# A change to a kernel

A Trainium2 kernel in Tile. Each change is traced through the code before it is run; then its result is given, and at the end why.

## The inputs

From the reference program:

~~~python
D_MODEL = 1024
BATCH = 1
SEQ = 256
DEPTH = 2
GRID_W = 64
CTX_LEN = 256
HEAD_DIM = 64
DIFF_HEADS = 4
DIFF_V_DIM = 2 * HEAD_DIM
WIN_Q_HEADS = 8
WIN_KV_HEADS = 2
WINDOW = 128
WIN_BLOCK = 128
Q_BLOCK = 128
ROPE_BASE = 10000.0
DIFF_QK_W = DIFF_HEADS * 2 * HEAD_DIM
DIFF_VW = DIFF_HEADS * DIFF_V_DIM
WIN_Q_W = WIN_Q_HEADS * HEAD_DIM
WIN_KV_W = WIN_KV_HEADS * HEAD_DIM
Q_W = DIFF_QK_W + WIN_Q_W
KV_W = DIFF_QK_W + DIFF_VW + 2 * WIN_KV_W
ATTN_PROJ_W = Q_W + KV_W
MIX_W = DIFF_VW + WIN_Q_W
HYENA_ORDER = 2
SHORT_CONV = 3
FILTER_EMB = 33
FILTER_HID = 64
FILTER_OUT_SCALE = 0.05
DECAY_TARGET = 1e-2
FAST_DECAY_PCT = 0.3
SLOW_DECAY_PCT = 1.5
N_EXPERTS = 16
N_GROUPS = 4
EXPERTS_PER_GROUP = N_EXPERTS // N_GROUPS
TOP_K = 2
EXPERT_FF = 1024
MOE_BLOCK = 128
LN_EPS = 1e-5
DEEPNORM_ALPHA = (2 * DEPTH) ** 0.25
DEEPNORM_BETA = (8 * DEPTH) ** -0.25
NEG_INF = -1e30
kernel_name = 'hybrid_diffattn_wingqa_hyena_groupmoe'
~~~

The reference program's inputs, by name, type and shape:

~~~text
x: float32 [1, 256, 1024]
c: float32 [1, 1024]
ctx: float32 [1, 256, 1024]
c_ctx: float32 [1024]
mod_w: float32 [2, 1024, 6144]
mod_b: float32 [2, 6144]
ln_g: float32 [2, 2, 1024]
ln_b: float32 [2, 2, 1024]
attn_w_in: float32 [1, 1024, 2304]
attn_lambda: float32 [1, 4, 64]
attn_subln_g: float32 [1, 128]
attn_sink: float32 [1, 8]
attn_w_out: float32 [1, 1024, 1024]
hy_w_in: float32 [1, 1024, 3072]
hy_conv_w: float32 [1, 3, 3072]
hy_conv_b: float32 [1, 3072]
hy_ffn_w_in: float32 [1, 33, 64]
hy_ffn_w_hid: float32 [1, 2, 64, 64]
hy_ffn_b: float32 [1, 3, 64]
hy_sin_freq: float32 [1, 3, 64]
hy_ffn_w_out: float32 [1, 64, 4096]
hy_skip: float32 [1, 2, 1024]
hy_w_out: float32 [1, 1024, 1024]
router_w: float32 [1024, 16]
router_bias: float32 [16]
exp_w_gate: float32 [2, 16, 1024, 1024]
exp_w_up: float32 [2, 16, 1024, 1024]
exp_w_down: float32 [2, 16, 1024, 1024]
~~~

## The kernel

This version passes the check below. Parts that the changes do not touch are left out, as marked.

~~~python
import math
from contextlib import ExitStack
import concourse.bass as bass
import concourse.tile as tile
from concourse import mybir
F32 = mybir.dt.float32
F32R = mybir.dt.float32r
BF16 = mybir.dt.bfloat16
I32 = mybir.dt.int32
AF = mybir.ActivationFunctionType
ALU = mybir.AluOpType
AX = mybir.AxisListType
ET = mybir.EngineType
PSUM = bass.MemoryType.PSUM
DRAM = bass.MemoryType.DRAM
N, D, NE, FF = 256, 1024, 16, 1024
KC = D // 128
ALPHA = 4 ** 0.25
EPS = 1e-5
LAM_INIT = 0.8 - 0.6 * math.exp(0.0)
NEG = -1e30
BIG = 1e30
PAD = -3e38
RING = 12
MORE = [4, 5]
DENSE = 2
ORDER = [2, 3, 4, 5, 6, 7, 8, 9, 10, 11, 12, 13]
# ... lines 28 to 39 stand in the diff
IOTAS = [32, 64]
MAGIC = 12582912.0
C_HI = 6.28125
C_LO = 2 * math.pi - 6.28125
PI_F = 3.1415925
OI = 0
OIO = 128
OKEY = OIO + 128 * len(IOTAS)
OI16 = OKEY + 16
OCAP = OI16 + 16
BKEEP = OCAP + 16
# ... lines 51 to 54 left out
def emit(tc, I, O):
# ... lines 56 to 58 left out
    with es:
        cp = es.enter_context(tc.tile_pool(name="cp", bufs=1))
        ring = es.enter_context(tc.tile_pool(name="ring", bufs=RING))
        accp = es.enter_context(tc.tile_pool(name="accp", bufs=1, space=PSUM))
# ... lines 63 to 66 left out
        def abank(i=None):
            if i is None:
                i = bturn[0]
                bturn[0] = (i + 1) % 6
            return accp.tile([128, 512], F32, name=f"acc{i}", tag=f"acc{i}")
# ... lines 72 to 77 left out
        slots = {"turn": RING - 1, "more": 0}
# ... lines 79 to 98 left out
        def load(src, shape, slot=None):
# ... lines 100 to 134 left out
        xs = cp.tile([128, 2, D], F32, name="xs")
        rw = cp.tile([128, KC, NE], F32, name="rw")
        rb = cp.tile([128, NE], F32, name="rb")
# ... lines 138 to 150 left out
        def setup(ip):
# ... lines 152 to 155 left out
            act.dma_start(out=xs, in_=I["x"].rearrange("o (t p) d -> p (o t) d", p=128))
# ... lines 157 to 174 left out
            pool.dma_start(out=rb, in_=I["router_bias"][None, :].to_broadcast([128, NE]))
# ... lines 176 to 204 left out
        def mod_vec(l, v):
# ... lines 206 to 220 left out
            def done():
                if v % 2 == 0:
                    sums[l] = abank()
# ... lines 224 to 231 left out
        def mod_fin(l, s, bank):
            mr = md.tile([128, 512], F32, name="mr", tag="mr")
            evac(mr, bank, "v")
# ... lines 235 to 254 left out
        def mod_first():
            for h in range(2):
                bank = abank()
                for i in range(4):
# ... lines 259 to 262 left out
                    for k in range(2):
                        for v in range(2):
                            j = 2 * k + v
                            pe.matmul(bank[32 * j:32 * j + 32, :], cz[:, 2 * i + k, :], w[:, k, v], start=(i == 0), stop=(i == 3),
                                      tile_position=(0, 32 * j))
                mr = md.tile([128, 512], F32, name="mr", tag="mr")
                evac(mr, bank, "v")
# ... lines 270 to 287 left out
        def ln_stats(r, e=0):
            st = sm.tile([128, 2, 6], F32, name="st")
            for hf in range(2):
                dve.bn_stats(st[:, hf, :], r[:, 512 * hf:512 * hf + 512])
# ... lines 292 to 298 left out
        def ln_core(r, xn, e=0, halves=1):
            mv, rs = ln_stats(r, e)
            w_ = D // halves
            for h in range(halves):
                s_ = slice(w_ * h, w_ * h + w_)
                dve.tensor_scalar(out=xn[:, s_], in0=r[:, s_], scalar1=mv[:, 0:1], scalar2=rs, op0=ALU.subtract, op1=ALU.mult)
        def transpose_affine(dstT, xn, sc, sh, t, bank=mbank):
            for c0 in range(0, KC, 4):
                tb = bank()
# ... lines 308 to 316 left out
            return a_.ins, d_.ins
# ... lines 318 to 325 left out
        def stage_h2():
            return hp.tile([128, 2, D], F32, name="h2", tag="h2")
        def mixer_tail(l, stage, mixT, wout, R):
            g1b = mod_bc(stage, l, 0, "g1b", sp)
            early = expert_loads(l, 0, most=MORE[l], new=True)
# ... lines 331 to 333 left out
            h2 = stage_h2()
            lg = abank()
            rws = stage.tile([128, KC, 32], F32, name="rws", tag="rws")
            dve.memset(rws, 0.0)
            dve.tensor_tensor(out=rws[:, :, 0:16], in0=rw, in1=ca[:, :, None].to_broadcast([128, KC, NE]), op=ALU.mult)
# ... lines 339 to 343 left out
            def project(t, banks, kh):
                for kc, hf in kh:
                    m = pe.matmul(banks[hf], mixT[:, kc, 128 * t:128 * t + 128], wout[kc // 2][:, kc % 2, 512 * hf:512 * hf + 512],
                                  start=(kc == 0), stop=(kc == KC - 1))
                return m.ins
            def normalize(t, banks):
                r = rr_[t]
                for hf in range(2):
                    s_ = slice(512 * hf, 512 * hf + 512)
                    dve.tensor_tensor(out=r[:, s_], in0=banks[hf], in1=g1b[:, s_], op=ALU.mult)
                    dve.scalar_tensor_tensor(out=r[:, s_], in0=xs[:, t, s_], scalar=ALPHA, in1=r[:, s_],
                                             op0=ALU.mult, op1=ALU.add)
                ln_core(r, h2[:, t, :], halves=2)
            def logits(t, engs):
                for c0 in range(0, KC, 4):
                    tb = mbank()
                    for dc in range(c0, c0 + 4):
                        pe.transpose(tb[:, 128 * (dc - c0):128 * (dc - c0) + 128], h2[:, t, 128 * dc:128 * dc + 128], ident)
# ... lines 362 to 370 left out
            prj = [[abank(), abank()] for _ in range(2)]
            project(0, prj[0], [(kc, hf) for kc in range(KC) for hf in range(2)])
            normalize(0, prj[0])
            m = project(1, prj[1], [(kc, hf) for hf in range(2) for kc in range(KC)])
            with tc.issue_after(m):
# ... lines 376 to 380 left out
            first = expert_loads(l, 0, have=early)
# ... lines 382 to 391 left out
            R["h2T"] = xnT
# ... lines 393 to 434 left out
            ws = rp.tile([128, 2], F32, name="r_ws", tag="r_ws", bufs=1)
            dve.scalar_tensor_tensor(out=R["sort"][:, 0], in0=rk[:, 32:48], scalar=16.0, in1=keyc, op0=ALU.mult, op1=ALU.add)
            dve.tensor_tensor(out=R["rank"], in0=rk[:, 0:32].rearrange("p (t e) -> p t e", t=2), in1=off, op=ALU.add)
            def weights():
                for t in range(2):
                    dve.scalar_tensor_tensor(out=sc[:, t, :], in0=e_[:, t, :], scalar=rsum[:, t:t + 1], in1=M[:, t, :], op0=ALU.mult, op1=ALU.mult)
                dve.tensor_reduce(out=ws, in_=sc, axis=AX.X, op=ALU.add)
                dve.reciprocal(ws, ws)
                dve.tensor_tensor(out=R["wt"], in0=sc, in1=ws[:, :, None].to_broadcast([128, 2, 16]), op=ALU.mult)
            def permute(mp):
                key, key2, srt = (R["sort"][:, i] for i in range(3))
# ... lines 446 to 448 left out
                ki = R["ints"][:, 2]
                dve.tensor_copy(ki, srt)
                dve.tensor_scalar(out=R["ints"][:, 0], in0=ki, scalar1=4, scalar2=511, op0=ALU.arith_shift_right, op1=ALU.bitwise_and)
                dve.tensor_scalar(out=R["ints"][:, 1], in0=ki, scalar1=15, scalar2=15, op0=ALU.bitwise_and, op1=ALU.bitwise_xor)
                dve.tensor_copy(key, R["ints"][:, 0])
                dve.tensor_tensor(out=key2, in0=key, in1=capc, op=ALU.is_gt)
                dve.tensor_reduce(out=key[:, 0:1], in_=key2, axis=AX.X, op=ALU.max)
                dve.tensor_copy(R["ints"][:, 3], key2)
                dve.tensor_copy(R["ints"][:, 2], key)
                dve.tensor_scalar(out=key2, in0=R["ints"][:, 0], scalar1=key[:, 0:1], scalar2=None, op0=ALU.add)
                dve.tensor_copy(R["ints"][:, 4], key2)
                big, Q = (mp.tile([128, 512], F32, name="s_B", tag=f"{t_}", bufs=1)[:, :n_] for t_, n_ in (("ac", 512), ("yb", 256)))
                big = big.rearrange("p (a b c) -> p a b c", a=2, b=16)
                Q = Q.rearrange("p (b c) -> p b c", b=16)
                num = mp.tile([128, 16], F32, name="s_num", tag="s_num", bufs=1)
                dve.tensor_copy(num, R["ints"][:, 1])
                dve.tensor_tensor(out=Q, in0=num[:, :, None].to_broadcast([128, 16, 16]), in1=i16[:, None, :].to_broadcast([128, 16, 16]),
                                  op=ALU.is_equal)
                for nm in ("rank", "wt"):
                    dve.tensor_tensor(out=big, in0=R[nm][:, :, None, :].to_broadcast([128, 2, 16, 16]),
                                      in1=Q[:, None].to_broadcast([128, 2, 16, 16]), op=ALU.mult)
                    dve.tensor_reduce(out=R[nm + "P"], in_=big, axis=AX.X, op=ALU.add)
            R["permute"], R["weights"] = permute, weights
            return h2, first
        def expert_of(l, nm, idx):
            return I[nm][l, idx] if isinstance(idx, int) else I[nm][l, bass.ds(idx, 1)].rearrange("o k f -> (o k) f")
        def expert_loads(l, idx, have=(), most=12, new=False):
            def src(nm, i):
                return expert_of(l, nm, idx)[256 * i:256 * i + 256, :].rearrange("(k p) f -> p k f", p=128)
            order = [(nm, i) for i in range(4) for nm in ("exp_w_gate", "exp_w_up")] + [("exp_w_down", i) for i in range(4)]
            ts = list(have)
            for nm, i in order[len(ts):]:
                ts.append(load(src(nm, i), [2, 1024], slot=len(ts) if new else None))
                if len(ts) == most:
                    break
            return ts
        class Expert:
            def __init__(self, mp, S, tab, h2, mod, g2):
                self.S, self.G, self.nn, self.mp, self.tab, self.h2, self.g2 = S, 128 // S, D * S // 128, mp, tab, h2, g2
                self.nb, self.mod = self.nn // 128, mod
                self.bank, self.mis = [abank(i) for i in range(6)], [mbank(i) for i in range(2)]
            def t(self, shape, name, bufs=1):
                return self.mp.tile(shape, F32, name=name, tag=name, bufs=bufs)
            def pick(self, between=None):
                S, nn = self.S, self.nn
                rank, wt = self.tab
                Pu, self.Pw = self.t([128, 2, 64], "Pu"), self.t([128, 2, 128], "Pw", 2)
                for t in range(2):
                    dve.tensor_scalar(out=Pu[:, t, 0:S], in0=iot[S][:, 0:S], scalar1=rank[:, t], scalar2=None, op0=ALU.is_equal)
                if between:
                    between()
                gb = self.mis[0]
                for t in range(2):
                    for j in range(self.G):
                        pe.matmul(gb[S * j:S * j + S, 0:nn], Pu[:, t, 0:S], self.h2[:, t, nn * j:nn * j + nn],
                                  start=(t == 0), stop=(t == 1), tile_position=(0, S * j))
                for t in range(2):
                    dve.tensor_scalar(out=self.Pw[:, t, :], in0=iot[S], scalar1=rank[:, t], scalar2=wt[:, t],
                                      op0=ALU.is_equal, op1=ALU.mult)
                self.xg = self.t([128, 512], "xg")
                evac(self.xg[:, 0:nn], gb[:, 0:nn], "a")
            def turn_in(self):
                S, nn, nb = self.S, self.nn, self.nb
                tb = self.mis[1]
                for b in range(nb):
                    pe.transpose(tb[:, 128 * b:128 * b + 128], self.xg[:, 128 * b:128 * b + 128], ident)
                self.xe = self.t([128, 512], "xe")[:, 0:KC * S].rearrange("p (k s) -> p k s", s=S)
                v = self.xe.rearrange("p (j b) s -> p b j s", b=nb)
                sc, sh = (m.rearrange("p (j b) -> p b j", b=nb)[:, :, :, None].to_broadcast([128, nb, self.G, S]) for m in self.mod)
                dve.tensor_tensor(out=v, in0=tb[:, 0:nn].rearrange("p (b j s) -> p b j s", b=nb, s=S), in1=sc, op=ALU.mult)
                return dve.tensor_tensor(out=v, in0=v, in1=sh, op=ALU.add).ins
            def weights_in(self):
                tb = self.mis[0]
                for t in range(2):
                    pe.transpose(tb[:, 128 * t:128 * t + 128], self.Pw[:, t, :], ident)
                self.PT = self.t([128, N], "PT", 2)
                evac(self.PT, tb[:, 0:N], "v")
            def up(self):
                S, nn, A = self.S, self.nn, self.bank[0:2]
                for kc in range(KC):
                    for m in range(2):
                        w = self.w[kc // 2 * 2 + m][:, kc % 2, :]
                        for j in range(self.G):
                            pe.matmul(A[m][S * j:S * j + S, 0:nn], self.xe[:, kc, :], w[:, nn * j:nn * j + nn],
                                      tile_position=(0, S * j), start=(kc == 0), stop=(kc == KC - 1))
                self.ac = self.t([128, 512], "ac")[:, 0:nn]
                act.activation(self.ac, A[0][:, 0:nn], AF.Silu)
                dve.tensor_tensor(out=self.ac, in0=self.ac, in1=A[1][:, 0:nn], op=ALU.mult)
            def turn_mid(self):
                nb, tb = self.nb, self.bank[0]
                for b in range(nb):
                    pe.transpose(tb[:, 128 * b:128 * b + 128], self.ac[:, 128 * b:128 * b + 128], ident)
                self.aT = self.t([128, 4, 128], "aT")
                evac(self.aT[:, 0:nb], tb[:, 0:self.nn].rearrange("p (a b) -> p a b", b=128), "a")
            def down(self):
                S, G, nn, nb, y = self.S, self.G, self.nn, self.nb, self.bank[2]
                for kc in range(KC):
                    w = self.w[8 + kc // 2][:, kc % 2, :]
                    lhs = self.aT[:, kc % nb, S * (kc // nb):S * (kc // nb) + S]
                    for q in range(G):
                        pe.matmul(y[S * q:S * q + S, 0:nn], lhs, w[:, nn * q:nn * q + nn], tile_position=(0, S * q),
                                  start=(kc == 0), stop=(kc == KC - 1))
                self.yb = self.t([128, 512], "yb")
                g2b, g2r = self.g2
                if S == 32:
                    dve.tensor_tensor(out=self.yb[:, 0:nn], in0=y[:, 0:nn], in1=g2r, op=ALU.mult)
                else:
                    for q in range(G):
                        r = slice(S * q, S * q + S)
                        dve.tensor_tensor(out=self.yb[r, 0:nn], in0=y[r, 0:nn], in1=g2b[r, nn * q:nn * q + nn], op=ALU.mult)
            def back(self):
                S, G, nn = self.S, self.G, self.nn
                ob = [self.bank[i] for i in (4, 5, 3, 2)]
                for t in range(2):
                    for q in range(G):
                        r = slice(S * q, S * q + S)
                        o = ob[q][:, nn * t:nn * t + nn] if S == 32 else ob[2 * t + q]
                        pe.matmul(o, self.PT[r, 128 * t:128 * t + 128], self.yb[r, 0:nn], start=True, stop=True, tile_position=(S * q, 0))
                for q in range(4):
                    if S == 32:
                        x_, o = xs[:, :, nn * q:nn * q + nn], ob[q].rearrange("p (t n) -> p t n", t=2)
                    else:
                        x_, o = xs[:, q // 2, nn * (q % 2):nn * (q % 2) + nn], ob[q]
                    dve.tensor_tensor(out=x_, in0=x_, in1=o, op=ALU.add)
        def dense_loads(l, ix, half, down):
            if down:
                w = expert_of(l, "exp_w_down", ix)
                return [load(w[512 * half + 256 * i:512 * half + 256 * i + 256, :].rearrange("(k p) f -> p k f", p=128), [2, 1024]) for i in range(2)]
            ws = [expert_of(l, nm, ix) for nm in ("exp_w_gate", "exp_w_up")]
            return [[load(w[512 * i:512 * i + 512, 512 * half:512 * half + 512].rearrange("(k p) f -> p k f", p=128), [4, 512]) for i in range(2)]
                    for w in ws]
        def dense_up(mp, bank, ws, h2T):
            hid = mp.tile([128, 4, N], F32, name="hid", tag="hid", bufs=1)
            for fb in range(4):
                b = bank[4 + fb % 2]
                for m in range(2):
                    for kc in range(KC):
                        pe.matmul(b[:, N * m:N * m + N], ws[m][kc // 4][:, kc % 4, 128 * fb:128 * fb + 128], h2T[:, kc, :],
                                  start=(kc == 0), stop=(kc == KC - 1))
                act.activation(hid[:, fb, :], b[:, 0:N], AF.Silu)
                dve.tensor_tensor(out=hid[:, fb, :], in0=hid[:, fb, :], in1=b[:, N:2 * N], op=ALU.mult)
            return hid
        def dense_down(mp, bank, ws, hid, wt, g2b):
            for hf in range(2):
                s_ = slice(512 * hf, 512 * hf + 512)
                for t in range(2):
                    b = bank[4 + t]
                    for fb in range(4):
                        pe.matmul(b, hid[:, fb, 128 * t:128 * t + 128], ws[fb // 2][:, fb % 2, s_], start=(fb == 0), stop=(fb == 3))
                    o = mp.tile([128, 512], F32, name="do", tag="do", bufs=2)
                    dve.scalar_tensor_tensor(out=o, in0=b, scalar=wt[:, t], in1=g2b[:, s_], op0=ALU.mult, op1=ALU.mult)
                    dve.tensor_tensor(out=xs[:, t, s_], in0=xs[:, t, s_], in1=o, op=ALU.add)
        ENG = [ET.PE, ET.Activation, ET.DVE, ET.Pool, ET.SP]
        def moe(l, h2, R, first, filler):
            with tc.tile_pool(name=f"mp{l}", bufs=2, reuse_waits="tile") as mp:
                g2b = mod_bc(mp, l, 1, "g2b", pool)
                g2r = mp.tile([128, 256], F32, name="g2r", tag="g2r", bufs=1)
                for q in range(4):
                    pool.dma_start(out=g2r[32 * q:32 * q + 32, :], in_=mdram[l, 1].rearrange("a b -> (a b)")[None, 256 * q:256 * q + 256].to_broadcast([32, 256]))
                h2T, ints = R["h2T"], R["ints"]
                def place(p):
                    return p if p < 2 else ORDER[p - 2] + 2
                def expert(p):
                    i = place(p)
                    tab = (R["rank"][:, :, 0:1], R["wt"][:, :, 0:1]) if p == 0 else (R["rankP"][:, :, i:i + 1], R["wtP"][:, :, i:i + 1])
                    return Expert(mp, SLOTS[i], tab, h2, (fold[:, l, 0], fold[:, l, 1]), (g2b, g2r))
                def number(row, i, engines, top):
                    return nc.values_load(ints[0:1, row, i:i + 1], engines=engines, min_val=0, max_val=top)
                lng = row_bc(mp, I["ln_g"][l, 0:1, :], "hid", pool)
                lnb = [mp.tile([128, 512], F32, name="do", tag="do", bufs=2) for _ in range(2)]
                for hf in range(2):
                    pool.dma_start(out=lnb[hf], in_=I["ln_b"][l, 0:1, 512 * hf:512 * hf + 512].to_broadcast([128, 512]))
                E = expert(0)
                E.pick(R["weights"])
# ... lines 623 to 665 stand in the diff
                        E.w = expert_loads(l, number(1, place(p), [ET.SP], NE - 1))
                        E.pick()
                        E.turn_in()
                        E.up()
                        E.weights_in()
                        E.turn_mid()
                        E.down()
                        E.back()
                        if p + 1 < NPOS:
                            rare(p + 1)
                        else:
                            with tc.If(number(2, 0, ENG, 1) > 0):
                                beyond()
                def beyond():
                    cap = mp.tile([128, 16], F32, name="cap", tag="cap", bufs=1)
                    dve.tensor_copy(cap, capc)
                    bank = [abank(i) for i in range(6)]
                    with tc.For_i(0, NE):
                        with tc.If(number(3, 0, ENG, 1) > 0):
                            ix = number(1, 0, [ET.SP], NE - 1)
                            wl = mp.tile([128, 2, 1], F32, name="wl", tag="wl", bufs=1)
                            for t in range(2):
                                dve.scalar_tensor_tensor(out=wl[:, t, :], in0=R["rankP"][:, t, 0:1], scalar=cap[:, 0:1], in1=R["wtP"][:, t, 0:1],
                                                         op0=ALU.is_ge, op1=ALU.mult)
                            for half in range(2):
                                hd = dense_up(mp, bank, dense_loads(l, ix, half, 0), h2T)
                                dense_down(mp, bank, dense_loads(l, ix, half, 1), hd, wl, g2b)
                        mv_ = mp.tile([128, 6, 16], F32, name="mv_", tag="mv_", bufs=1)
                        ni = mp.tile([128, 5, 16], I32, name="ni", tag="ni", bufs=1)
                        dve.tensor_copy(ni, ints)
                        dve.tensor_copy(ints[:, :, 0:15], ni[:, :, 1:16])
                        for i, nm in enumerate(("rankP", "wtP")):
                            dve.tensor_copy(mv_[:, 2 * i:2 * i + 2], R[nm])
# ... lines 699 to 705 stand in the diff
                        ln_core(xs[:, t, :], xs[:, t, :], 1)
        hp = es.enter_context(tc.tile_pool(name="hp", bufs=1))
        def hm(shape, nm):
            return hp.tile(shape, F32, name=nm, tag="h2")
        rp = es.enter_context(tc.tile_pool(name="rp", bufs=1))
        def routing_tables():
            r = {nm: rp.tile([128, 2, 16], F32, name=nm, tag=nm, bufs=2) for nm in ("rank", "wt", "rankP", "wtP")}
            r["sort"] = rp.tile([128, 3, 16], F32, name="sort", tag="sort")
            r["ints"] = rp.tile([128, 5, 16], I32, name="ints", tag="ints", bufs=2)
            return r
        R = routing_tables()
        mixT = hm([128, KC, N], "mixT")
        with tc.tile_pool(name="s0", bufs=1) as s0:
# ... lines 719 to 725 left out
            for dc in range(KC):
                tb = mbank()
                for t in range(4):
                    src = xs[:, t, :] if t < 2 else ctx3[:, t - 2, :]
# ... lines 730 to 732 left out
            for h in mod_first():
                dcs = slice(4 * h, 4 * h + 4)
# ... lines 735 to 747 left out
            def tmp(nm="tmp"):
# ... lines 749 to 760 left out
            def proj(c0, width, toks, fin):
                st = {}
                def piece(t):
# ... lines 764 to 768 left out
                    bank = abank()
                    for kc in range(KC):
                        pe.matmul(bank[:, 0:width], hT[:, kc, 128 * t:128 * t + 128], st["w"][kc // per][:, kc % per, :],
                                  start=(kc == 0), stop=(kc == KC - 1))
                    fin(t, bank)
                return [lambda t=t: piece(t) for t in toks]
            def fin_ka(t, bank):
                o = tmp()
                if t < 2:
                    do_rope(o.rearrange("p (h g d) -> p h g d", d=64, g=2), bank.rearrange("p (h g d) -> p h g d", d=64, g=2), t, 8)
                else:
                    evac(o, bank, "a")
# ... lines 781 to 784 left out
            def fin_q(dst, pair):
                def fin(t, bank):
                    o = s0.tile([128, 4, 3, 64], F32, name="zq", tag="zq")
                    pool.memset(o[:, :, 1, :], 0.0)
                    do_rope(o[:, :, 0::2, :], pair(bank), t, 8)
                    for half in range(2):
                        tb = mbank()
                        for b in range(4):
                            src = o[:, b].rearrange("p c d -> p (c d)")[:, 64 * half:64 * half + 128]
                            pe.transpose(tb[:, 128 * b:128 * b + 128], src, ident)
                        evac(dst(half)[:, :, 128 * t:128 * t + 128], tb.rearrange("p (a b) -> p a b", a=4), "a")
# ... lines 796 to 798 left out
            def fin_va(t, bank):
                evac(va[:, t, :], bank, "a")
            def fin_kw(t, bank):
                o = tmp()[:, 0:128]
                v4 = lambda x_: x_.rearrange("p (a g d) -> p a g d", g=2, d=64)
                if t < 2:
                    do_rope(v4(o), v4(bank[:, 0:128]), t, 2)
                else:
                    evac(o, bank[:, 0:128], "a")
# ... lines 808 to 810 left out
                evac(vw[:, t, :], bank[:, 128:256], "a")
# ... lines 812 to 819 left out
            def diff_scores(h, qc):
                mx = sm.tile([128, 2], F32, name="mx")
                sums = sm.tile([128, 2], F32, name="sums")
                bk = [abank(), abank()]
# ... lines 824 to 844 left out
            def win_scores(hp_, qc):
# ... lines 846 to 848 left out
                bk = [abank(), abank()]
# ... lines 850 to 893 left out
            kb = [abank() for _ in range(4)]
# ... lines 895 to 943 left out
        if True:
            wo = out_weights(I["attn_w_out"][0])
            rmore = more_ring(0)
            with tc.tile_pool(name="s0b", bufs=1, reuse_waits="tile") as s0b:
                h2, first = mixer_tail(0, s0b, mixT, wo, R)
# ... lines 949 to 951 left out
        def filt_mlp():
# ... lines 953 to 966 left out
            hid = zT
            kdim = 33
            for a in range(3):
                b = mbank()
                w = hfi if a == 0 else hfh[:, a - 1, :]
                pe.matmul(b[0:64, 0:N], w, hid[0:kdim, :], start=True, stop=True)
# ... lines 973 to 982 left out
                hid, kdim = h, 64
# ... lines 984 to 987 left out
            fl_state["hs"] = hs
        def spec_loads(o, q):
            c0 = FQ * q
            fwo = fp.tile([128, FQ], F32, name="fwo", tag="fwo")
            fov = I["hy_ffn_w_out"][0].rearrange("k (a o c) -> a k o c", a=2, o=2)
            for a in range(2):
                pool.dma_start(out=fwo[64 * a:64 * a + 64, :], in_=fov[a, :, o, c0:c0 + FQ])
            if o == 0:
                fl_state["dec"] = fp.tile([128, 2, FQ], F32, name="dec", tag="dec")
                pool.dma_start(out=fl_state["dec"], in_=I["cst_decay"][:, c0:c0 + FQ].rearrange("(t p) c -> p t c", p=128))
            skr = fp.tile([1, FQ], F32, name="skr", tag="skr")
            pool.dma_start(out=skr, in_=I["hy_skip"][:, o, c0:c0 + FQ])
            fl_state["in"] = fwo, fl_state["dec"], skr
        def filt_spec(o, q):
            hs, FF = fl_state["hs"], fl_state["FF"]
            c0 = FQ * q
            fwo, dec, skr = fl_state["in"]
            PM = fp.tile([128, 2, 2, FQ], F32, name="PM", tag="PM")
            for t in range(2):
                b = abank()
                for a in range(2):
                    pe.matmul(b[:, FQ * a:FQ * a + FQ], hs[:, a, 128 * t:128 * t + 128], fwo, start=True, stop=True)
                dve.tensor_tensor(out=PM[:, t], in0=b[:, 0:2 * FQ].rearrange("p (a c) -> p a c", a=2),
                                  in1=dec[:, t, None, :].to_broadcast([128, 2, FQ]), op=ALU.mult)
            dve.tensor_tensor(out=PM[0:1, 0, 0, :], in0=PM[0:1, 0, 0, :], in1=skr, op=ALU.add)
            sg = fp.tile([128, 4, FQ], F32, name="stg", tag="stg")
            for c in range(4):
                b = abank()
                for t in range(2):
                    pe.matmul(b[:, 0:FQ], FF[:, t, c, :], PM[:, t, c % 2, :], start=(t == 0), stop=(t == 1))
                evac(sg[:, c, :], b[:, 0:FQ], "v")
            pool.dma_start(out=spec[o, :, :, c0:c0 + FQ].rearrange("j p c -> p j c"), in_=sg)
        oq = [(o, q) for q in range(D // FQ) for o in range(2)]
        def filler(p):
            if p == 0:
                filt_mlp()
                spec_loads(*oq[0])
            for i in [i for i, p_ in enumerate(FILL) if p_ == p]:
                filt_spec(*oq[i])
                if i + 1 < len(oq):
                    spec_loads(*oq[i + 1])
        def win_tile(s, i, slot=None):
            return load(wi[512 * i:512 * i + 512, 512 * s:512 * s + 512].rearrange("(k p) n -> p k n", p=128), [4, 512], slot=slot)
# ... lines 1031 to 1037 stand in the diff
            hTh = hm([128, KC, N], "hTh")
            with tc.tile_pool(name="s1a", bufs=1) as sa:
                x1T = sa.tile([128, 2, D], F32, name="x1T")
                vT = sa.tile([128, 2, D], F32, name="vT")
                scr = {nm: sa.tile([128, 2, 512], F32, name=nm) for nm in ("ed", "su", "ms", "md")}
                hT = sa.tile([128, KC, N], F32, name="hT1", tag="hT1")
# ... lines 1044 to 1050 stand in the diff
                    wsp[s] = [[wtile().rearrange("p (k n) -> p k n", k=4) for _ in range(2)] for w in ws]
                    for i in range(2):
                        for k in range(0, 4, 2):
                            split(ws[i][:, k:k + 2], wsp[s][i][1][:, k:k + 2], wsp[s][i][0][:, k:k + 2], pool if (i, k) in WPOOL[s] else dve)
                win_loads(0)
                for t in range(2):
                    last = transpose_affine(hT, xs, fold1[:, 0], fold1[:, 1], t, abank if t else mbank)
                with tc.issue_after(last[0]), tc.issue_after(last[1]):
                    for t in range(2):
                        split(hT[:, :, 128 * t:128 * t + 128], hTh[:, :, 128 * t:128 * t + 128], hTl[:, :, 128 * t:128 * t + 128])
                    win_loads(1)
                gb = sa.tile([128, 2, D], F32, name="gb", tag="Y", bufs=2)
                for a, nm in enumerate(("ln_g", "ln_b")):
                    pool.dma_start(out=gb[:, a], in_=I[nm][0, 1:2, :].to_broadcast([128, D]))
# ... lines 1065 to 1069 left out
                def win(s):
                    for cc in range(4):
                        ch = 4 * s + cc
                        b = abank()
# ... lines 1074 to 1080 left out
                        act.activation(u, b[:, 0:N], AF.Identity, bias=ccol[:, 72 + ch:73 + ch], scale=ccol[:, 24 + ch:25 + ch])
                        dve.scalar_tensor_tensor(out=u[:, 1:N], in0=b[:, 0:N - 1], scalar=ccol[:, ch:ch + 1], in1=u[:, 1:N],
                                                 op0=ALU.mult, op1=ALU.add)
                        dve.scalar_tensor_tensor(out=u[:, 0:N - 1], in0=b[:, 1:N], scalar=ccol[:, 48 + ch:49 + ch], in1=u[:, 0:N - 1],
                                                 op0=ALU.mult, op1=ALU.add)
                        if s < 4:
                            tb = mbank()
                            for t in range(2):
                                pe.transpose(tb[:, 128 * t:128 * t + 128], u[:, t::2], ident)
                            dst = vT if s < 2 else x1T
                            c1 = 128 * (ch % 8)
# ... lines 1092 to 1097 stand in the diff
                    for c in range(2):
                        be, bg = abank(), abank()
                        pe.matmul(be, FW[:, c, :], src[:, 0, s_], start=True, stop=True)
                        pe.matmul(bg, FW[:, 2 + c, :], src[:, 1, s_], start=True, stop=True)
                        act.activation(ed[:, c], be, AF.Copy)
                        dve.tensor_tensor(out=su[:, c], in0=bg, in1=ed[:, c], op=ALU.add)
                        dve.tensor_tensor(out=ed[:, c], in0=ed[:, c], in1=bg, op=ALU.subtract)
                    prods = []
                    eng = dve
                    for nm, v, H in (("ms", su, sp_[0]), ("md", ed, sp_[1])):
                        sh = [128, 2, 512]
                        m = scr[nm]
                        eng.tensor_tensor(out=m, in0=v, in1=H[:, 0:1, s_].to_broadcast(sh), op=ALU.mult)
                        eng.tensor_tensor(out=v, in0=v, in1=H[:, 1:2, s_].to_broadcast(sh), op=ALU.mult)
                        eng.tensor_tensor(out=m[:, 0], in0=m[:, 0], in1=v[:, 1], op=ALU.subtract)
                        eng.tensor_tensor(out=m[:, 1], in0=m[:, 1], in1=v[:, 0], op=ALU.add)
# ... lines 1114 to 1120 stand in the diff
                    for t in range(2):
                        b = abank()
                        for c in range(2):
                            pe.matmul(b, IW[:, 2 * t + c, :], Y[:, t, c, :], start=(c == 0), stop=(c == 1))
                        dve.tensor_tensor(out=vT[:, t, s_], in0=b, in1=x1T[:, t, s_], op=ALU.mult)
                def inv2(Y, s):
                    for cc in range(4):
                        b = abank()
                        for t in range(2):
                            for c in range(2):
                                pe.matmul(b[:, 128 * t:128 * t + 128], Y[:, t, c, 128 * cc:128 * cc + 128], IW[:, 2 * t + c, :],
                                          start=(c == 0), stop=(c == 1))
                        ch = 4 * s + cc
                        eo = lambda a: a[:, ch, :].rearrange("p (j t) -> p t j", t=2)
                        dve.tensor_tensor(out=eo(z2T), in0=b[:, 0:N].rearrange("p (t j) -> p t j", t=2), in1=eo(x2c), op=ALU.mult)
                win(0)
                sp0 = spec_load(0)
# ... lines 1138 to 1146 stand in the diff
                inv1(A0, 0)
                sp1 = spec_load(1)
                win_loads(4)
                win(3)
                inv1(A1, 1)
                B0 = fwd(vT, sp1, 0)
                win_loads(5)
                hTl2 = sa.tile([128, KC, N], F32, name="hTl2", tag="hT1")
                act.activation(r_(hTl2[:, :, :]), hTl, AF.Copy)
                x2c = sa.tile([128, KC, N], F32, name="x2c", tag="x2c")
# ... lines 1157 to 1165 left out
            with tc.tile_pool(name="s1b", bufs=1, reuse_waits="tile") as s1b:
                h2, first = mixer_tail(1, s1b, z2T, wo, R)
        gp = es.enter_context(tc.tile_pool(name="gp", bufs=1, reuse_waits="tile", side="right"))
        gbf = gp.tile([128, 2, D], F32, name="gbf")
        for a, nm in enumerate(("ln_g", "ln_b")):
            pool.dma_start(out=gbf[:, a], in_=I[nm][1, 1:2, :].to_broadcast([128, D]))
        moe(1, h2, R, first, None)
        ov = O["out"].rearrange("o (t p) d -> p (o t) d", p=128)
        st = [ln_stats(xs[:, t, :], 1) for t in range(2)]
        for t in range(2):
            mv, rs = st[t]
            for hf in range(2):
                s_ = slice(512 * hf, 512 * hf + 512)
                dve.scalar_tensor_tensor(out=xs[:, t, s_], in0=xs[:, t, s_], scalar=mv[:, 0:1], in1=gbf[:, 0, s_], op0=ALU.subtract, op1=ALU.mult)
                dve.scalar_tensor_tensor(out=xs[:, t, s_], in0=xs[:, t, s_], scalar=rs, in1=gbf[:, 1, s_], op0=ALU.mult, op1=ALU.add)
                if t:
                    (act if hf else sp).dma_start(out=ov[:, t, s_], in_=xs[:, t, s_])
            if t == 0:
                sp.dma_start(out=ov[:, t, :], in_=xs[:, t, :])
# ... lines 1185 to 1222 left out
def kernel(**inputs):
# ... lines 1224 to 1227 left out
    arrays, I = {}, {}
    every = {k: np.ascontiguousarray(inputs[k]) for k in _INS}
    every.update(constants())
    for name, a in every.items():
        arrays[f"in_{name}"] = a
        I[name] = nc.dram_tensor(f"in_{name}", a.shape, mybir.dt.from_np(a.dtype), kind="ExternalInput").ap()
# ... lines 1234 to 1238 left out
~~~

## The check

Each version is built for the chip and then run in the instruction-level simulator with its race detector on. The run must end, and the outputs must be finite and agree with the reference within bounds. A version can fail by a data race, a semaphore race, a deadlock, NaN or inf, wrong values, a read of memory that it has not written, or a refusal by the build. The simulator fills memory that was never written with NaN and refuses most reads of bytes that still belong to an earlier tile. Tile gives a tile its slot at its first write; tiles of one tag take their slots in the order in which the code first writes them, while other ready work may be reordered; a deadlock over slots is found when the kernel is built.

## Change 1, to the kernel above

~~~diff
--- before.py
+++ after.py
@@ -28,12 +28,13 @@
 NPOS = 2 + len(ORDER)
 SLOTS = [32, 32, 256, 256, 64, 64] + [32] * 10
 PIECES = {1 + i: (i // 4, i // 2 % 2, i % 2) for i in range(4 * DENSE)}
-FILL = [0, 8, 9, 9, 10, 10, 11, 11]
+FILL = [0, 0, 4, 6, 8, 8, 9, 9]
 MODS = (12, 34)
 MLAG = 2
 RLAG = 3
-RARE = 12
-NAHEAD = 1
+RARE = 10
+NEST = 9
+NAHEAD = 4
 WPOOL = [[]] * 6
 WSPLIT = [1, 2, 3, 4, 5]
 FQ = 256
@@ -623,43 +624,6 @@
                 with tc.issue_after(E.turn_in()):
                     R["permute"](mp)
                 second = expert_loads(l, 1, most=MORE[l])
-                hid, last = {}, None
-                for p in range(RARE):
-                    if p == 0:
-                        E.w = first
-                    else:
-                        ix = number(1, place(p), [ET.SP], NE - 1) if p > 1 else 1
-                        E.w = expert_loads(l, ix, have=second if p == 1 else (), most=8)
-                        if p in PIECES:
-                            r, half, down = PIECES[p]
-                            dw = dense_loads(l, number(1, 2 + r, [ET.SP], NE - 1), half, down)
-                        E.w = expert_loads(l, ix, have=E.w)
-                    E.up()
-                    if last:
-                        last.back()
-                    nxt = expert(p + 1) if p + 1 < RARE else None
-                    if nxt:
-                        nxt.pick()
-                    if p == 0:
-                        for t in range(2):
-                            dve.tensor_tensor(out=xs[:, t, :], in0=h2[:, t, :], in1=lng, op=ALU.mult)
-                            for hf in range(2):
-                                s_ = slice(512 * hf, 512 * hf + 512)
-                                dve.tensor_tensor(out=xs[:, t, s_], in0=xs[:, t, s_], in1=lnb[hf], op=ALU.add)
-                    E.turn_mid()
-                    if p in PIECES:
-                        if down:
-                            dense_down(mp, E.bank, dw, hid[r], R["wtP"][:, :, 2 + r:3 + r], g2b)
-                        else:
-                            hid[r] = dense_up(mp, E.bank, dw, h2T)
-                    if filler:
-                        filler(p)
-                    if nxt:
-                        nxt.turn_in()
-                    E.weights_in()
-                    E.down()
-                    E, last = nxt, E
-                last.back()
                 def rare(p):
                     with tc.If(number(4, place(p), ENG, N + 1) > 0):
                         E = expert(p)
@@ -699,7 +663,50 @@
                             dve.tensor_copy(R[nm][:, :, 0:15], mv_[:, 2 * i:2 * i + 2, 1:16])
                         dve.tensor_copy(mv_[:, 4], cap)
                         dve.tensor_copy(cap[:, 0:15], mv_[:, 4, 1:16])
-                rare(RARE)
+                hid, last = {}, None
+                for p in range(RARE):
+                    if p == NEST:
+                        last.back()
+                        last = None
+                        rare(RARE)
+                        E = expert(p)
+                        E.pick()
+                        E.turn_in()
+                    if p == 0:
+                        E.w = first
+                    else:
+                        ix = number(1, place(p), [ET.SP], NE - 1) if p > 1 else 1
+                        E.w = expert_loads(l, ix, have=second if p == 1 else (), most=8)
+                        if p in PIECES:
+                            r, half, down = PIECES[p]
+                            dw = dense_loads(l, number(1, 2 + r, [ET.SP], NE - 1), half, down)
+                        E.w = expert_loads(l, ix, have=E.w)
+                    E.up()
+                    if last:
+                        last.back()
+                    nxt = expert(p + 1) if p + 1 < RARE and p + 1 != NEST else None
+                    if nxt:
+                        nxt.pick()
+                    if p == 0:
+                        for t in range(2):
+                            dve.tensor_tensor(out=xs[:, t, :], in0=h2[:, t, :], in1=lng, op=ALU.mult)
+                            for hf in range(2):
+                                s_ = slice(512 * hf, 512 * hf + 512)
+                                dve.tensor_tensor(out=xs[:, t, s_], in0=xs[:, t, s_], in1=lnb[hf], op=ALU.add)
+                    E.turn_mid()
+                    if p in PIECES:
+                        if down:
+                            dense_down(mp, E.bank, dw, hid[r], R["wtP"][:, :, 2 + r:3 + r], g2b)
+                        else:
+                            hid[r] = dense_up(mp, E.bank, dw, h2T)
+                    if filler:
+                        filler(p)
+                    if nxt:
+                        nxt.turn_in()
+                    E.weights_in()
+                    E.down()
+                    E, last = nxt, E
+                last.back()
                 act.activation(dumm, epsc[:, 0:1], AF.Sqrt)
                 if l == 0:
                     for t in range(2):
@@ -1031,7 +1038,7 @@
         with tc.tile_pool(name="fp", bufs=1, reuse_waits="tile", side="right") as fp:
             wi = I["hy_w_in"][0]
             moe(0, h2, R, first, filler)
-            ws0 = [win_tile(0, i, -1) for i in range(NAHEAD)]
+            ws0 = [win_tile(j // 2, j % 2, -1) for j in range(NAHEAD)]
         less_ring(rmore)
         R = routing_tables()
         if True:
@@ -1044,7 +1051,7 @@
                 hTl = sa.tile([128, KC, N], F32, name="hTl", tag="x2c")
                 wsp = {}
                 def win_loads(s):
-                    ws = [win_tile(s, i) if s or i >= NAHEAD else ws0[i] for i in range(2)]
+                    ws = [ws0[j] if j < NAHEAD else win_tile(s, j % 2) for j in (2 * s, 2 * s + 1)]
                     if s not in WSPLIT:
                         wsp[s] = [(w, w) for w in ws]
                         return
@@ -1092,6 +1099,7 @@
                             evac(dst[:, :, c1:c1 + 128], tb[:, 0:N].rearrange("p (a b) -> p a b", a=2), "a")
                 def spec_load(o):
                     return [load(spec[o, 2 * i:2 * i + 2].rearrange("a p c -> p a c"), [2, 1024]) for i in range(2)]
+                st_ = {}
                 def fwd(src, sp_, s):
                     s_ = slice(512 * s, 512 * s + 512)
                     ed, su = scr["ed"], scr["su"]
@@ -1114,7 +1122,8 @@
                         prods.append(m)
                     Y = sa.tile([128, 2, 2, 512], F32, name="Y", tag="Y", bufs=2)
                     for c, op in enumerate((ALU.add, ALU.subtract)):
-                        dve.tensor_tensor(out=Y[:, c], in0=prods[0], in1=prods[1], op=op)
+                        m = dve.tensor_tensor(out=Y[:, c], in0=prods[0], in1=prods[1], op=op)
+                    st_["last"] = m.ins
                     return Y
                 def inv1(Y, s):
                     s_ = slice(512 * s, 512 * s + 512)
@@ -1138,9 +1147,10 @@
                 win_loads(2)
                 win(1)
                 A0 = fwd(vT, sp0, 0)
-                for t in range(2):
-                    dve.tensor_tensor(out=xs[:, t, :], in0=xs[:, t, :], in1=gb[:, 0], op=ALU.mult)
-                    dve.tensor_tensor(out=xs[:, t, :], in0=xs[:, t, :], in1=gb[:, 1], op=ALU.add)
+                with tc.issue_after(st_["last"]):
+                    for t in range(2):
+                        dve.tensor_tensor(out=xs[:, t, :], in0=xs[:, t, :], in1=gb[:, 0], op=ALU.mult)
+                        dve.tensor_tensor(out=xs[:, t, :], in0=xs[:, t, :], in1=gb[:, 1], op=ALU.add)
                 win_loads(3)
                 win(2)
                 A1 = fwd(vT, sp0, 1)
~~~

### Trace

1. The diff, in order.
 - Hunk 1: `FILL` moves the eight filter pieces to p = 0, 0, 4, 6, 8, 8, 9, 9. `RARE` becomes 10, `NEST` is 9, `NAHEAD` is 4. This touches banks acc0-acc5 and fp tags `PM`, `stg`, `fwo`, `dec`, `skr`.
 - Hunks 2 and 3: the expert loop moves below the definitions of `rare` and `beyond`. At p = 9 it runs `last.back()`, then `rare(RARE)`, then a fresh `expert(9)`. This touches `ints`, `rankP`, `wtP` and the mp tags.
 - Hunks 4 and 5: four ring tiles are loaded ahead instead of one, and `win_loads` picks `ws0[j]`.
 - Hunks 6 and 7: `st_["last"]` holds the last instruction of `fwd`.
 - Hunk 8: the `xs` affine is queued behind that instruction.

2. Indices of the loop. `ORDER` has 12 entries, so `NPOS` is 14. The loop covers p = 0..9 and `rare` covers 10..13. `PIECES` has keys 1..8, so `hid[r]` is written and read before p = 9. At p = 8 `nxt` is None, so `E, last = nxt, E` leaves E = None and last = expert 8. At p = 9, `last.back()` runs, `last = None`, and E is rebuilt with `pick` and `turn_in` before `E.up()`. `if last` is then false, so `back` is not run twice. The final `last.back()` is that of expert 9. The Python flow is sound.

3. Does the nest spoil tables that expert 9 reads? `beyond` executes `dve.tensor_copy(ints[:, :, 0:15], ni[:, :, 1:16])` and the like for `rankP` and `wtP`, sixteen times. Every column then holds old column 15. Expert 9 afterwards reads column `place(9)` = 9 + 2 = 11. If `beyond` is taken, expert 9 computes with the wrong table. It is entered only under `number(2, 0, ENG, 1) > 0`, an overflow flag set by the routing data, which the printed lines do not fix. This is a real dependence, but possible rather than certain.

4. Filter pieces: are all eight produced? `filler` is called for p = 0..9. The pieces are i = 0, 1 at p = 0; 2 at 4; 3 at 6; 4, 5 at 8; 6, 7 at 9. `oq` has 4 * 2 = 8 entries with FQ = 256. Each `filt_spec(i)` is followed by `spec_loads(i + 1)`, so the inputs are named in time. `dec` is allocated at o = 0 and reused at o = 1, which is the following piece. Coverage is complete.

5. Bank use of one piece. `filt_spec` calls `abank()` for t = 0, 1 and for c = 0..3, six times, and `bturn` runs modulo 6. Every piece therefore takes each of acc0..acc5 once and leaves the turn unchanged. `accp` has bufs=1, so a new tile of tag acc4 gets its slot only after the previous acc4 tile is released, after all its accessors.

6. Which expert banks are open while the filler runs? At p = 4, `PIECES[4]` is i = 3, (0, 1, 1), a down piece; p = 6 gives (1, 0, 1) and p = 8 gives (1, 1, 1), also down. `dense_down(mp, E.bank, ...)` writes `bank[4 + t]`, so E.bank[4] and E.bank[5] own their slots before `filler(p)`. The same tiles are used again by `ob = [self.bank[i] for i in (4, 5, 3, 2)]` in `back`. They are released only after `E.back()`, which the code writes after the filler. E.bank[2] is first written in `down` and E.bank[3] in `back`, both after the filler as well.

7. Does one piece at such a p stall for ever? Its acc4 and acc5 matmuls must wait for `E.back()`, while its acc2 and acc3 must be written and released before `down` and `back`. If the turn starts at 0, the t banks are acc0 and acc1, and c = 0..3 take acc2, acc3, acc4, acc5. The acc2 and acc3 products need only `PM`, so they finish. `down` and `back` follow, then the acc4 and acc5 products. Starts of 1 or 2 work likewise. Starts of 3, 4 or 5 would put acc4 or acc5 before `PM` and close a cycle. The passing code had exactly one piece at p = 8, which fixes the start to 0..2, and step 5 shows that the phase does not move. Pieces at p = 4 and p = 6 close on that ground.

8. Two pieces at p = 8 (i = 4 and i = 5). Call them X and Y. Both are written before `E.weights_in()` and `E.down()`.
 - X needs acc4, which waits for E.bank[4], hence for E(8).back().
 - `PM = fp.tile([128, 2, 2, FQ], ..., tag="PM")` lies in `fp` with bufs=1. Y's `PM` gets its slot only after X's `PM` is released, after all four of X's c products.
 - With a start of 0..2, acc4 is one of X's c banks, so X's `PM` is not released before E(8).back().
 - Y's acc2 tile is emptied either into Y's `PM` (if a t bank) or after a product of Y's `PM` (if a c bank). Either way its release follows Y's `PM`, hence E(8).back().
 - E(8).bank[2] is first written in `down`, `y = self.bank[2]`, and stands behind Y's acc2 in tag order.
 - `back` multiplies `self.yb`, which `down` makes from that bank.

9. Can reordering open it? The chain is back(8) → yb → E.bank[2] → release of Y's acc2 → Y's `PM` → release of X's `PM` → X's acc4 product → release of E.bank[4] → back(8). Each link is a data dependence or a slot in tag order, so moving other ready work changes nothing. Before the change the pairs stood at p = 9, 10 and 11, outside `PIECES`, where E.bank[4] is not yet written when the filler runs. The pairs at p = 0 and p = 9 are likewise free of it.

10. The rest, briefly. `NAHEAD` = 4 gives j = 0..3 for s = 0 and s = 1, and `win_loads(s)` uses indices 2s and 2s + 1. The slot code of `load` is left out. `st_["last"]` is set by `A0 = fwd(vT, sp0, 0)` before its use, and the affine reads `gb`, loaded earlier. Its edge runs forward on the same engine, from the end of `fwd` to later VectorE work.

11. Weighing. The table shift in step 3 needs overflow routing. The cycle of steps 8 and 9 exists for every start of the turn and on every schedule, and is met while the kernel is built. The forecast is a slot deadlock over the PSUM banks at p = 8.

Verdict before the run: it deadlocks (chance of passing: 10 in 100).

### Result

The version deadlocked.

~~~text
DeadlockException: Deadlock detected!
Tile dec_4074 (needed by I-4075, InstDMACopy from kernel.py::1004) is waiting for a slot of tag 'dec' (without tag= or offset=, a tile's tag is its name) of pool 'fp' (bufs=1); all of that tag's slots are held by dec_3529.
Tile skr_4076 (needed by I-4077, InstDMACopy from kernel.py::1006) is waiting for a slot of tag 'skr' (without tag= or offset=, a tile's tag is its name) of pool 'fp' (bufs=1); all of that tag's slots are held by skr_4041.
Tile acc4_4029 (needed by I-4030, InstMatmult from kernel.py::1024) is waiting for a slot of tag 'acc4' (without tag= or offset=, a tile's tag is its name) of pool 'accp' (bufs=1); all of that tag's slots are held by acc4_3711.
Tile acc5_4033 (needed by I-4034, InstMatmult from kernel.py::1024) is waiting for a slot of tag 'acc5' (without tag= or offset=, a tile's tag is its name) of pool 'accp' (bufs=1); all of that tag's slots are held by acc5_3712.
Tile PM_4043 (needed by I-4047, InstTensorTensor from kernel.py::1017) is waiting for a slot of tag 'PM' (without tag= or offset=, a tile's tag is its name) of pool 'fp' (bufs=1); all of that tag's slots are held by PM_4010.
Tile fwo_5385 (needed by I-5386, InstDMACopy from kernel.py::1001) is waiting for a slot of tag 'fwo' (without tag= or offset=, a tile's tag is its name) of pool 'fp' (bufs=1); all of that tag's slots are held by fwo_4071.
If the tiles on a line above must be live at the same time, raise bufs= for their tag or give some of them another tag.
  line 1245, in kernel: with tile.TileContext(nc) as tc:
~~~

## Trying a fix

Steps 8 and 9 found this cycle. acc4_4029 and acc5_4033 are X's products, held off by acc4_3711 and acc5_3712 until `back`; PM_4010 therefore blocks Y's PM_4043. One piece at p = 8 suffices; moving Y to p = 9 keeps the nest and early filter work.

~~~diff
--- before.py
+++ after.py
@@ -29,5 +29,5 @@
 SLOTS = [32, 32, 256, 256, 64, 64] + [32] * 10
 PIECES = {1 + i: (i // 4, i // 2 % 2, i % 2) for i in range(4 * DENSE)}
-FILL = [0, 0, 4, 6, 8, 8, 9, 9]
+FILL = [0, 0, 4, 6, 8, 9, 9, 9]
 MODS = (12, 34)
 MLAG = 2
~~~

At p = 8 one piece fills acc2 and acc3, then `down` and `back` free acc4 and acc5. At p = 9 expert 9 has not yet written banks 2 to 5, so three pieces run in turn, and all eight remain covered. Left risks are the table shift of step 3, which needs overflow routing, and four ring tiles loaded ahead through the left-out body of `load`. Both could hide behind this fault; passing is likelier. Chance of passing: 77 in 100.

The patched version passed the check.

The run confirms that one piece at p = 8 and three at p = 9 get their slots; it was not run on a chip. The patch cures the fault for the check and gives up only piece 5's place at p = 8. Writing the pieces into expert 8's own bank tiles would be another place to mend. The pass does not clear the table shift of step 3, nor does it prove any hunk alone.

## Why change 1 failed

The rule is that of the check: a tile gets its slot at its first write, and tiles of one tag are first written in code order. Before the change `FILL` held one piece at p = 8, and the pairs stood at p = 9 to 11, outside `PIECES`, so no second `PM` ahead of expert 8's `down` waited on a bank that `dense_down` had left open.

On a chip. The build stops while the instructions are being ordered, so no program exists and nothing reaches a chip.

The trace in hindsight. Right, and by the real cause. Steps 8 and 9 decided it: the cycle through `PM`, acc4 and the bank of `down`.

The ids confirm step 8's pair: `dec_3529` was loaded before the bank tile `acc4_3711`, which fits p = 8 and not p = 0. Step 7's range of 0..2 for the start narrows to 0, since `acc4_4029` and `acc5_4033` are the last two products. Step 7 closed p = 4 and p = 6 by leaning on the earlier pass; the patched version, which keeps both, agrees.

The second fault, in step 3, the table left shifted by `beyond` before expert 9, still stands in the patched version. Its pass does not show whether `beyond` was entered. Step 10 left the slots of `load` open on left-out lines; the patched version passed with `NAHEAD` = 4.

To carry over. When a schedule list moves filler work that draws from a rotating set of one-buffer PSUM tags, check for each position which bank tiles the surrounding work already holds and releases only later. Count two pieces at one position separately, since a one-buffer tile such as `PM` can tie the second to the first.
